# A change to a kernel

A Trainium2 kernel in raw Bass. Each change is traced through the code before it is run; then its result is given, and at the end why.

## The inputs

From the reference program:

~~~python
D_MODEL = 1024
BATCH = 1
SEQ = 256
DEPTH = 1
HEAD_DIM = 64
SB_HEADS = 4
DSA_HEADS = 4
NSA_HEADS = 4
BRANCH_WIDTH = 4 * HEAD_DIM
IDX_HEADS = 4
IDX_DIM = 64
DSA_TOPK = 256
CMP_LEN = 32
CMP_STRIDE = 16
CMP_HIDDEN = 128
SEL_LEN = 64
SEL_TOPN = 16
WINDOW = 512
N_MEM = 256
MEM_HEADS = 4
MEM_HEAD_DIM = 64
D_FF = ((8 * D_MODEL + 3 * 256 - 1) // (3 * 256)) * 256
Q_BLOCK = 128
ROPE_THETA = 10000.0
RMS_EPS = 1e-6
FORCED_SCORE = 1e4
IN_SPLITS = (
    ('q_a', SB_HEADS * HEAD_DIM), ('k_a', SB_HEADS * HEAD_DIM), ('v_a', SB_HEADS * HEAD_DIM),
    ('q_b', DSA_HEADS * HEAD_DIM), ('k_b', HEAD_DIM), ('v_b', HEAD_DIM),
    ('q_idx', IDX_HEADS * IDX_DIM), ('k_idx', IDX_DIM), ('w_idx', IDX_HEADS),
    ('q_c', NSA_HEADS * HEAD_DIM), ('k_cmp', HEAD_DIM), ('v_cmp', HEAD_DIM),
    ('k_sel', HEAD_DIM), ('v_sel', HEAD_DIM), ('k_win', HEAD_DIM), ('v_win', HEAD_DIM),
    ('g_c', NSA_HEADS * 3),
    ('g_merge', 3 * D_MODEL),
)
FOX_HEADS = 8
def setup_inputs(seed=0):
    out = dict(first_inputs(seed))
    for name, value in second_inputs(seed + 1).items():
        if name != "x":
            out[name + "_2"] = value
    return out
def setup_inputs(seed=0):
    import zlib
    import numpy as np
    out = dict(_drawn_inputs(seed))
    spreads = {}
    factors = {'cmp_pos_k': 8.0,
     'cmp_pos_v': 3.814,
     'norm_mem_q': 8.0,
     'norm_mem_kv': 6.516,
     'q_norm_gain_2': 8.0,
     'k_norm_gain_2': 8.0,
     'fox_out_gain_2': 8.0,
     'ret_out_gain_2': 8.0}
    for name, (base, spread) in spreads.items():
        noise = np.random.default_rng([zlib.crc32(name.encode()), seed]).standard_normal(out[name].shape)
        drawn = base * np.exp(spread * noise) if base else spread * noise
        out[name] = __import__('jax').numpy.asarray(drawn.astype(out[name].dtype))
    for name, factor in factors.items():
        out[name] = (out[name] * factor).astype(out[name].dtype)
    return out
~~~

## The kernel

This version passes the check below. Parts that the changes do not touch are left out, as marked.

~~~python
from contextlib import ExitStack
import numpy as np
import concourse.bass as bass
from concourse import mybir
F32 = mybir.dt.float32
F32R = mybir.dt.float32r
ALU = mybir.AluOpType
ACT = mybir.ActivationFunctionType
X = mybir.AxisListType.X
P = 128
T = 256
NT = T // P
# ... lines 13 to 73 left out
def plan():
# ... lines 75 to 82 left out
    for i in range(2, 16):
        blocks += [("mlp_in", i), ("mlp_out", i - 2)]
    blocks += [("mlp_out", 14), ("mlp_out", 15)]
    where = {b: s for s, b in enumerate(blocks)}
    table, raw, split_to, round_to = [], [], [0], [0]
    def add(*step):
        table.append(step)
    def split(upto):
        rounds(upto)
        while split_to[0] <= min(upto, len(blocks) - 1):
            add("residue", split_to[0])
            split_to[0] += 1
# ... lines 95 to 105 left out
    def block(*b, evac_now=True, ahead=True, hidden_first=False, between=None):
# ... lines 107 to 120 left out
        if evac_now and b[0] not in ("up", "out", "mem_o", "ffn_out", "out2", "mlp_out"):
# ... lines 122 to 210 left out
    steps([("scores", 4), ("scores", 5), ("topk", 0, 3), ("turn_o", 0)])
    block("gate", 6, ahead=False, between=[("cmp_scores",), ("rounds", "gate", 8)])
    steps([("turn_p", 4), ("turn_p", 5), ("scores", 6), ("scores", 7)])
    block("gate", 7, ahead=False, between=[("pv", 4), ("pv", 5), ("turn_cmp_p",), ("split", "gate", 8), ("topk", 1, 0), ("turn_qk", 6)])
    steps([("turn_p", 6), ("turn_p", 7), ("scores", 8), ("scores", 9), ("topk", 1, 1), ("split", "gate", 9)])
    block("gate", 8, ahead=False, evac_now=False, between=[("cmp_pv",), ("o_group", 1)])
    steps([("rounds", "gate", 10), ("pv", 6), ("pv", 7), ("turn_p", 8), ("turn_p", 9), ("scores", 10), ("scores", 11)])
    evac(where["gate", 8])
    steps([("split", "gate", 10), ("topk", 1, 2)])
    block("gate", 9, ahead=False, evac_now=False, between=[("pv", 8), ("pv", 9)])
    steps([("rounds", "gate", 11), ("turn_p", 10), ("turn_p", 11), ("scores", 0), ("scores", 1)])
    evac(where["gate", 9])
    steps([("split", "gate", 11), ("topk", 1, 3)])
    block("gate", 10, ahead=False, evac_now=False, between=[("pv", 10), ("pv", 11)])
    steps([("rounds", "up", 0), ("turn_p", 0), ("turn_p", 1), ("scores", 2), ("scores", 3)])
# ... lines 226 to 228 left out
    steps([("rounds", "up", 2), ("turn_p", 2), ("turn_p", 3)])
# ... lines 230 to 234 left out
    split(where["out", 0])
    add("merge", 1, 2), add("merge", 1, 3)
    block("up", 1, ahead=False)
    rounds(where["out", 1])
    add("merge", 2, 0), add("merge_sum", 0), add("merge", 2, 1), add("merged_lo", 0)
    add("merge", 2, 2), add("merge", 2, 3), add("merge_sum", 1)
    split(where["out", 1])
    add("merged_lo", 1)
    rounds(where["out", 2])
    add("merge_sum", 2), add("merge_sum", 3)
    add("merged_lo", 2), add("merged_lo", 3)
    block("out", 0)
    block("out", 1)
    for c in range(4):
        add("u_split", 1, c)
        add("ssq", 1, c)
    sum_squares(1)
    block("out", 2)
    block("out", 3, ahead=False, between=[("ssq_cols", 1), ("rstd", 1), ("diag", 1), ("split", "mem_q")])
    residual(0, 2)
    block("mem_k", ahead=False, evac_now=False)
    sum_squares(2)
    split(where["mem_v",])
    add("rstd_row", 1)
    evac(where["mem_k",])
    block("mem_q", ahead=False, between=[("split", "mem_o")])
    add("ssq_cols", 2), add("rstd", 2)
    rounds(where["ffn_in", 0])
    add("mem_v", 0)
    for u in range(12, 16):
# ... lines 265 to 270 stand in the diff
    split(where["ffn_in", 0])
    add("pv", 12), add("pv", 13)
    add("o_mem", 0)
    add("pv", 14), add("pv", 15)
    add("o_mem", 1)
    add("turn_mem", 0), add("turn_mem", 1)
    split(where["ffn_in", 1])
    block("mem_o", ahead=False)
    residual(1, 3)
    parts = {"first": table}
    table = parts["ffn"] = []
    block("ffn_in", 0, evac_now=False, ahead=False)
    sum_squares(3)
    split(where["ffn_in", 2])
    block("ffn_in", 1, evac_now=False, ahead=False, between=[("ssq_cols", 3), ("rstd", 3), ("diag", 3)])
    split(where["ffn_in", 3])
    add("rstd_row", 3)
    evac(where["ffn_in", 0])
    evac(where["ffn_in", 1])
    for i in range(1, 11):
        block("ffn_in", 2 * i)
        if i == 1:
            add("hidden", hidden.pop(0))
            add("c_act")
            add("weigh_cols")
        if 2 <= i <= 9:
            more_ada()
        block("ffn_in", 2 * i + 1)
        if 2 <= i <= 9:
# ... lines 300 to 312 left out
    after = {0: [], 1: [("rope2", 0)], 2: [("diag", 4)], 3: [("rstd_row", 4), ("rope2", 1)],
# ... lines 314 to 319 left out
             11: [("ret_pv", 2), ("ret_pv", 3), ("scores", 16), ("scores", 17), ("o_group", 8)],
             12: [("turn_p", 16), ("turn_p", 17), ("scores", 18), ("scores", 19), ("mix", 0, 0)]}
    inside = {10: [("turn_fox", i) for i in range(4)], 11: [("turn_fox", i) for i in range(4, 8)]}
    for j in range(13):
        if j:
            block("proj2", j, between=inside.get(j))
        for step in after.get(j, ()):
            add(*step)
        if j in (4, 6, 10, 11):
            more_ada()
    block("proj2", 13, between=[("pv", 16), ("pv", 17)])
    steps([("turn_p", 18), ("turn_p", 19), ("scores", 20), ("scores", 21), ("mix_scale", 0, 0)])
    block("proj2", 14, between=[("pv", 18), ("pv", 19)])
    steps([("turn_p", 20), ("turn_p", 21), ("scores", 22), ("scores", 23), ("mix_scale", 0, 1), ("mix_tanh", 0),
           ("mix_gate", 0, 0), ("ada_bias", 12, 20), ("mod", 1)])
    block("proj2", 15, between=[("pv", 20), ("pv", 21), ("mix_gate", 0, 1), ("mix", 1, 0)])
    steps([("turn_p", 22), ("turn_p", 23), ("mix_scale", 1, 0)])
    block("proj2", 16, ahead=False, between=[("pv", 22), ("pv", 23), ("turn_mixed", 2), ("turn_mixed", 3),
                                                 ("rounds", "out2", 3)])
    steps([("mix_tanh", 1), ("mix", 1, 1), ("split", "out2", 3), ("mix_gate", 1, 0), ("rounds", "out2", 0)])
    block("out2", 2, ahead=False)
    steps([("mix_scale", 1, 1), ("mix_gate", 1, 1), ("split", "out2", 0)])
    block("out2", 3, ahead=False, between=[("rounds", "out2", 1), ("turn_mixed", 0), ("turn_mixed", 1)])
    steps([("split", "out2", 1), ("shift", 1)])
    block("out2", 0, ahead=False)
    block("out2", 1, ahead=False)
    split(where["mlp_in", 0])
    rounds(where["mlp_in", 1])
    residual(3, 6)
    split(where["mlp_in", 1])
    table = parts["mlp"] = []
    block("mlp_in", 0, evac_now=False, ahead=False)
    sum_squares(6)
    split(where["mlp_in", 2])
# ... lines 354 to 361 stand in the diff
        block("mlp_in", i, evac_now=False, ahead=i > 2)
        if i == 2:
            rounds(where["mlp_in", 3])
            evac(where["mlp_in", 2])
            add("hidden", where["mlp_in", 1])
            split(where["mlp_in", 3])
        if i == 5:
            add("u_norm", 6, 6), add("u_norm", 6, 7)
        rounds(where["mlp_out", i - 1])
        if i > 2:
            evac(where["mlp_in", i])
        block("mlp_out", i - 2)
        add("hidden", where["mlp_in", i])
        if i < 5:
            add("u_norm", 6, 2 * i - 4), add("u_norm", 6, 2 * i - 3)
        if 7 <= i < 11:
            more_ada()
        if i == 12:
            add("ada_bias", 20, 24)
    block("mlp_out", 14)
    block("mlp_out", 15)
    for c in range(4):
        add("residual", 4, c)
    return parts, blocks, where, raw
UNITS = [("b", t, hp) for t in range(NT) for hp in range(2)] + [("c", t, h) for t in range(NT) for h in range(4)]
UNITS += [("mem", t, hp) for t in range(NT) for hp in range(2)] + [("fox", t, hp) for t in range(NT) for hp in range(4)]
GROUP = {"b": lambda t: 2, "c": lambda t: 3 + t, "mem": lambda t: 5 + 5 * t, "fox": lambda t: 6 + t}
UNIT_ENDS = {7: 3, 11: 4, 3: 2, 19: 6, 23: 7}
RSTD_ORDER = {0: 0, 1: 1, 2: 2, 3: 3, 5: 4, 4: 5, 6: 6}
RESIDUAL = {2: "out", 3: "mem_o", 5: "ffn_out", 6: "out2"}
ROW_SLOT = {0: 0, 1: 1, 3: 2, 5: 0, 4: 1, 6: 2}
EXP_ORDER = {u: 4 + n for n, u in enumerate([4, 5, 6, 7, 8, 9, 10, 11, 0, 1, 2, 3] + list(range(12, 24)))}
PV_ORDER = {u: n if u < 16 else n + RH for u, n in EXP_ORDER.items()}
PV_RET = EXP_ORDER[16]
# ... lines 396 to 421 left out
def weight_stream(w):
# ... lines 423 to 433 left out
    of = dict(
# ... lines 435 to 442 left out
        mlp_out=lambda j: whole_rows(w["w_mlp_out_2"][0], j), ada=ada,
# ... lines 444 to 450 left out
def two_blocks_kernel(nc, d, stream, consts_dram, out_dram):
    parts, blocks, where, raw_order = plan()
    table = [step for part in parts.values() for step in part]
    with ExitStack() as ctx:
# ... lines 455 to 457 left out
        def sem(name):
            if name not in names:
                names[name] = ctx.enter_context(nc.semaphore(name))
            return names[name]
# ... lines 462 to 545 left out
        o_mem = work[:, 0:NT * 256].rearrange("p (t c) -> p t c", t=NT)
# ... lines 547 to 558 left out
        def shaped(flat, what, s=None):
            kind = what[0]
            if kind in ("up", "out", "ffn_out", "out2", "mlp_out", "mem_o"):
# ... lines 562 to 579 left out
        turn_of = {"stream": 0, "score": 0, "turn": 0}
        POOL = {"stream": (0, 1), "score": (4, 5), "turn": (6, 7)}
# ... lines 582 to 585 left out
        def free(ins, key):
            return ins.then_inc(freed[lease[key][0]], 1)
# ... lines 588 to 610 left out
        def prob_of(u):
            return masked[:, u - 14, :] if u in (14, 15) else prob[:, EXP_ORDER[u] % 2, :]
        def prob_t_of(u):
            return work[:, 512 * (u - 12):512 * (u - 11)] if u in (14, 15) else prob_t[:, EXP_ORDER[u] % 2, :]
# ... lines 615 to 620 left out
        def _(pe):
            def claim(key, bank):
                if bank in POOL:
                    turn_of[bank] ^= 1
                    bank = POOL[bank][turn_of[bank]]
                if uses[bank]:
                    pe.wait_ge(freed[bank], uses[bank])
                uses[bank] += 1
                lease[key] = (bank, fills[bank] + 1, uses[bank])
                stay_warm(banks[bank], IDLE.get(key, 0))
                return banks[bank]
# ... lines 632 to 660 left out
            def by_token(s, key, bank, x_hi, x_lo, n, ready=None, cut=None):
                ps = banks[lease[key][0]] if cut else claim(key, bank)
# ... lines 663 to 675 left out
            def by_feature(s, key, bank, x_hi, x_lo, ready=None, cut=None, wide=0):
                ps = banks[lease[key][0]] if cut else claim(key, bank)
# ... lines 678 to 696 left out
            def accumulate(s, cut, group, x_hi, x_lo, k0, first, last_one):
# ... lines 698 to 700 left out
                for c in half(4, cut):
                    key = (group, c)
                    ps = claim(key, bank_of(c)) if first and key not in lease else banks[bank_of(c)]
# ... lines 704 to 716 left out
            def take(s, cut=None):
                kind, j = blocks[s][0], blocks[s][-1]
                key = ("block", s)
                if kind == "proj2" and PROJ2_BLOCKS[j][0] == FF:
                    ps = claim(key, "stream")
# ... lines 722 to 724 left out
                elif kind == "proj" and j == 8:
                    ps = claim(key, "stream")
# ... lines 727 to 739 left out
                elif kind == "mem_k":
                    last = by_feature(s, key, "score", mem_t_hi, mem_t_lo, split_of(1))
                elif kind == "mem_q":
                    last = by_feature(s, key, 1, u_hi, u_lo, split_of(2), cut)
                elif kind == "ffn_in":
                    last = by_feature(s, key, j if j < 2 else "score", u_hi, u_lo, split_of(3) if j == 0 else None, cut, 7 if j in (2, 4, 7) else 0)
# ... lines 746 to 749 left out
                else:
                    if kind == "out":
                        if j == 0:
                            claim((kind, 0), 0)
                        pe.wait_ge(sem("merged_split"), j + 1)
                        args = (merged_hi, merged_lo, 2 * j, j == 0, j == 3)
                    elif kind == "out2":
                        wait_evacuated(pe, ("turn_mixed", j))
                        part = mixed[:, int(j < 2)]
                        args = (part[:, 0], part[:, 1], 2 * (j % 2), j == 2, j == 1)
                    elif kind == "mem_o":
                        claim((kind, 0), 0)
                        for t in range(NT):
                            wait_evacuated(pe, ("turn_mem", t))
                        args = (mem_t_hi, mem_t_lo, 0, True, True)
                    else:
                        n = 11 if kind == "ffn_out" else 16
                        pe.wait_ge(sem("hidden_ready"), 2 * j + 2 if kind == "ffn_out" else 22 + j + 1)
                        args = (hid_hi, hid_lo, 2 * (j % 2), j == 0, j == n - 1)
                    last, key = accumulate(s, cut, kind, *args)
                    if not args[4] and cut != 0:
                        used_at[s] = ("block_used", sum(x[0] == "block_used" for x in used_at.values()) + 1)
                        last.then_inc(sem("block_used"), 1)
                        return
                if cut == 0:
                    return
                fill(last, key)
                used_at[s] = (key,)
                used_at[PROJ2_0] = (("shift", 5),)
            def mlp_in(s, j, cut):
                if j >= RAW_MLP:
                    if j == RAW_MLP:
# ... lines 782 to 788 stand in the diff
                    return
                w_hi, w_lo = weights(s)
                keys = [("mlp", j, m) for m in range(2)]
                if j == 0:
                    outs = [claim(keys[m], MLP_BANK[0][m]) for m in range(2)]
                    pe.wait_ge(sem("shift_lo"), KD + 1)
                    for k in range(KD):
                        pe.wait_ge(sem("raw6_lo"), k + 1)
                        for m in range(2):
                            f = slice(m * P, m * P + P)
                            last = step([outs[m][:, 0:T + 2]], k, ([(w_hi[:, k, f], w_lo[:, k, f])],
                                                                   [(wide_hi[:, k, 0:T + 2], wide_lo[:, k, 0:T + 2])]))
                            if k == KD - 1:
                                fill(last, keys[m])
                else:
                    for m in half(2, cut):
                        out = claim(keys[m], MLP_BANK[j if j < 4 else 3 * (j % 2)][m])
                        f = slice(m * P, m * P + P)
                        fill(product(out[:, 0:T + 2], [
                            (w_hi[:, k, f], w_lo[:, k, f], wide_hi[:, k, 0:T + 2], wide_lo[:, k, 0:T + 2]) for k in range(KD)]),
                            keys[m])
                if cut != 0:
                    used_at[s] = (keys[1],)
            def mem_v(i):
                s = where["mem_v",]
                key = ("block", s)
                if i == 0:
                    claim(key, 0)
                ps = banks[0]
                w_hi, w_lo = weights(s)
# ... lines 819 to 826 left out
            def up(s, j, cut):
                w_hi, w_lo = weights(s)
                x_hi, x_lo = (turned_hi, turned_lo) if j == 0 else (u_hi[:, 2 * j:, :], u_lo[:, 2 * j:, :])
                for c in half(4, cut):
                    ps = claim(("up", j, c), c)
# ... lines 832 to 853 left out
            def raw_product(n, k):
                s = PROJ2_0
                key, other = ("block", s), ("shift", n)
                if k == 0:
                    raw_banks[n] = claim(key, "stream"), claim(other, "stream")
# ... lines 859 to 873 left out
            def ssq_cols(n, c=None):
                ps = banks[lease["ssq_cols", n][0]] if c else claim(("ssq_cols", n), "turn")
# ... lines 876 to 891 left out
            def rstd_row(n):
                ps = claim(("rstd_row", n), "turn")
# ... lines 894 to 896 left out
            def turn_qk(i):
                ps = claim(("turn_qk", i), "turn")
# ... lines 899 to 914 left out
            def turn_tail():
                ps = claim(("turn_tail",), "turn")
# ... lines 917 to 921 left out
            def stick(hd):
                ps = claim(("stick", hd), "score")
# ... lines 924 to 930 left out
            def suffix(hd):
                pe.wait_ge(sem("softplus_ready"), hd + 1)
                ps = claim(("suffix", hd), "turn")
# ... lines 934 to 938 left out
            def pv_stick(hd):
                pe.wait_ge(sem("exp_done"), hd + 1)
                if hd == 0:
                    claim(("o", 0), O_BANK[0])
# ... lines 943 to 950 left out
            def index(t):
                n = P * (t + 1)
                for i in range(2):
                    ps = claim(("index", t, i), "score")
# ... lines 955 to 961 left out
                    fill(last, ("index", t, i))
            def turn_cmp(i):
                ps = claim(("turn_cmp", i), "turn")
                if i == 0:
                    pe.wait_ge(sem("rope_done"), 3)
                else:
                    wait_evacuated(pe, ("block", where["proj", 7]))
                c = (KCMP, VCMP)[i]
                for t in range(NT):
                    last = nc.tensor.transpose(ps[0:HD, t * P:t * P + P], proj[:, t, c:c + HD], ident)
                fill(last, ("turn_cmp", i))
            def cmp_product(i, part):
                key = ("cmp_hidden", i)
                w = shaped(raw_ready(pe, ("cmp_w1", i)), ("cmp_w1", i))
                ps = banks[lease[key][0]] if part else claim(key, "turn")
                pe.wait_ge(sem("cmp_in_ready"), i + 1)
                x = cmp_in[:, i, :].rearrange("p (k n) -> p k n", k=16)
                for k in half(16, part):
                    last = nc.tensor.matmul(ps[:, 0:16], w[:, k, :], x[:, k, :], start=(k == 0), stop=(k == 15))
                if part:
                    fill(last, key)
            def cmp_kv():
                pe.wait_ge(sem("cmp_hid_ready"), 1)
                pe.wait_ge(sem("w2_loaded"), 16 * 3)
                ps = claim(("cmp_kv",), "turn")
                nc.tensor.matmul(ps[:, 0:NC], w2k[:, :, :].rearrange("p a b -> p (a b)"), hid_k[:, :],
                                 start=True, stop=True)
                fill(nc.tensor.matmul(ps[:, HD:2 * HD], hid_v[:, :, :].rearrange("p a b -> p (a b)"), w2v[:, :],
                                      start=True, stop=True), ("cmp_kv",))
# ... lines 991 to 997 stand in the diff
                        at = 16 * (4 * t + 2 * m)
                        last = nc.tensor.matmul(ps[:, at:at + 32], qk_t[:, S_QC + m, t * P:t * P + P], both,
                                                start=True, stop=True)
                fill(last, ("cmp_scores",))
            def turn_cmp_p():
                pe.wait_ge(sem("cmp_p_ready"), 1)
                ps = claim(("turn_cmp_p",), "turn")
                for t in range(NT):
                    last = nc.tensor.transpose(ps[:, t * P:t * P + P], cmp_in[:, 0, t * P:t * P + P], ident)
                fill(last, ("turn_cmp_p",))
            def cmp_pv():
                wait_evacuated(pe, ("turn_cmp_p",))
                ps = claim(("o", 1), O_BANK[1])
                for t in range(NT):
                    last = nc.tensor.matmul(ps[:, t * T:t * T + T], cmp_in[:, 1, t * P:t * P + P], vc_bd,
                                            start=True, stop=True)
                fill(last, ("o", 1))
            def scores(u):
                kind, t, i = UNITS[u]
                n = T if kind == "mem" else P * (t + 1)
                tok = slice(t * P, t * P + P)
                if u == 4:
                    wait_evacuated(pe, ("turn_qk", 3))
                if u == 0:
                    wait_evacuated(pe, ("turn_qk", 6))
                if u == 12:
                    wait_evacuated(pe, ("block", where["mem_q",]))
                    wait_evacuated(pe, ("block", where["mem_k",]))
                if u == 16:
                    for c in range(8):
                        wait_evacuated(pe, ("turn_fox", c))
                ps = claim(("scores", u), {14: 1, 15: 2}.get(u, "score"))
                if kind == "c":
                    r = slice(HD * (i % 2), HD * (i % 2) + HD)
                    last = nc.tensor.matmul(ps[:, 0:2 * n].rearrange("p (s n) -> p s n", s=2),
                                            qk_t[r, S_QC + i // 2, tok], qk_t[r, S_KSW:S_KSW + 2, 0:n],
                                            start=True, stop=True)
                else:
                    for m in range(2):
                        r = slice(HD * i, HD * i + HD)
                        if kind == "b":
                            q, k = qk_t[r, S_QB + m, tok], qk_t[r, S_KB, 0:n]
                        elif kind == "mem":
                            q, k = qm_t[r, m, tok], km_t[r, m, :]
                        else:
                            q, k = fox_t[0:AUG, 2 * i + m, tok], fox_t[0:AUG, FH + 2 * i + m, 0:n]
                        last = nc.tensor.matmul(ps[:, m * n:m * n + n], q, k, start=True, stop=True)
                fill(last, ("scores", u))
# ... lines 1046 to 1052 stand in the diff
                fill(last, ("turn_p", u))
            def pv(u):
                kind, t, i = UNITS[u]
                keys = NT if kind == "mem" else t + 1
                g = GROUP[kind](t)
                if ("o", g) not in lease:
                    claim(("o", g), O_BANK[g])
                if u == 12:
                    wait_evacuated(pe, ("block", where["mem_v",]))
                if u == 16:
                    wait_evacuated(pe, ("block", where["proj2", PROJ2_LAST[FV]]))
                wait_evacuated(pe, ("turn_p", u))
                for m in range(2):
                    at = HD * {"b": 4 * t + 2 * i + m, "c": 2 * i + m, "mem": 4 * t + 2 * i + m, "fox": 2 * i + m}[kind]
                    for kt in range(keys):
                        c = HD * (2 * i + m)
                        v = {"b": lambda: proj[:, kt, VB:VB + HD],
                             "c": lambda: proj[:, kt, (VSEL, VWIN)[m]:(VSEL, VWIN)[m] + HD],
                             "mem": lambda: vm[:, kt, HD * (i + 2 * m):HD * (i + 2 * m) + HD],
                             "fox": lambda: proj2[:, kt, FV + c:FV + c + HD]}[kind]()
                        p = prob_t_of(u)[:, (m * keys + kt) * P:(m * keys + kt + 1) * P]
                        last = nc.tensor.matmul(banks[O_BANK[g]][:, at:at + HD], p, v,
                                                start=(kt == 0), stop=(kt == keys - 1))
                last.then_inc(sem("pv_done"), 1)
            def turn_o(c):
                if c < 2:
                    wait_evacuated(pe, ("o", 2 * c))
                else:
                    pe.wait_ge(sem("branch_c_done"), NT)
                ps = claim(("turn_o", c), "turn")
                for m in range(2):
                    for t in range(NT):
                        x = o_rows[:, t, 256 * c + m * P:256 * c + m * P + P]
                        last = nc.tensor.transpose(ps[:, m * T + t * P:m * T + t * P + P], x, ident)
                fill(last, ("turn_o", c))
            def turn_mem(t):
                wait_evacuated(pe, ("o", GROUP["mem"](t)))
                ps = claim(("turn_mem", t), "turn")
                for m in range(2):
                    last = nc.tensor.transpose(ps[:, m * P:m * P + P], o_mem[:, t, m * P:m * P + P], ident)
                fill(last, ("turn_mem", t))
            def forget():
                ps = claim(("forget",), "turn")
                wait_evacuated(pe, ("block", where["proj2", FF_BLOCK]))
                for t in range(NT):
                    last = nc.tensor.transpose(ps[:, FH * t:FH * t + FH], logit_t[:, t * P:t * P + P],
                                               ident[0:FH, 0:FH])
                fill(last, ("forget",))
            def forget_sum():
                ps = claim(("forget_sum",), "turn")
                pe.wait_ge(sem("log_f_ready"), 1)
                nc.tensor.matmul(ps[:, 0:FH], cst("prefix"), soft[:, 0, :], start=True, stop=True)
                nc.tensor.matmul(ps[:, FH:2 * FH], cst("prefix"), soft[:, 1, :], start=True, stop=False)
                fill(nc.tensor.matmul(ps[:, FH:2 * FH], ones[:, :], soft[:, 0, :], start=False, stop=True),
# ... lines 1107 to 1113 stand in the diff
                        last = nc.tensor.transpose(ps[0:AUG, m * T + t * P:m * T + t * P + P],
                                                   aug[:, t, i // 4, hd, :], ident)
                fill(last, ("turn_fox", i))
            def turn_ret(i):
                ps = claim(("turn_ret", i), "turn")
                pe.wait_ge(sem("rope2_done"), 1 + i // 2)
                for m in range(2):
                    c = (RQ, RK)[i // 2] + RD * (2 * (i % 2) + m)
                    for t in range(NT):
                        last = nc.tensor.transpose(ps[:, m * T + t * P:m * T + t * P + P],
                                                   proj2[:, t, c:c + RD], ident)
                fill(last, ("turn_ret", i))
            def ret_scores(hd):
                if hd == 0:
                    for i in range(4):
                        wait_evacuated(pe, ("turn_ret", i))
                ps = claim(("ret_scores", hd), "score")
                q, k = ret_t[:, hd, :], ret_t[:, RH + hd, :]
                nc.tensor.matmul(ps[:, 0:T], k[:, 0:P], q, start=True, stop=True)
                fill(nc.tensor.matmul(ps[:, T:T + P], k[:, P:T], q[:, P:T], start=True, stop=True),
                     ("ret_scores", hd))
            def ret_pv(hd):
                wait_evacuated(pe, ("ret_scores", hd))
                if hd == 0:
                    claim(("o", 8), O_BANK[8])
                    claim(("o", 9), O_BANK[9])
                    wait_evacuated(pe, ("block", where["proj2", PROJ2_LAST[RV]]))
                w, c = prob[:, hd % 2, :], RV + RD * hd
                o0, o1 = (banks[O_BANK[8 + t]][:, RD * hd:RD * hd + RD] for t in range(NT))
# ... lines 1143 to 1146 left out
            def turn_mixed(c):
                ps = claim(("turn_mixed", c), "turn")
# ... lines 1149 to 1155 left out
            run(dict(block=take, mem_v=mem_v, raw=raw_product, ssq_cols=ssq_cols, rstd_row=rstd_row, turn_qk=turn_qk, turn_tail=turn_tail, stick=stick, suffix=suffix,
                     pv_stick=pv_stick, index=index, turn_cmp=turn_cmp, cmp_product=cmp_product, cmp_kv=cmp_kv,
                     cmp_scores=cmp_scores, turn_cmp_p=turn_cmp_p, cmp_pv=cmp_pv, scores=scores, turn_p=turn_p,
                     pv=pv, turn_o=turn_o, turn_mem=turn_mem, forget=forget, forget_sum=forget_sum,
                     turn_fox=turn_fox, turn_ret=turn_ret, ret_scores=ret_scores, ret_pv=ret_pv,
                     turn_mixed=turn_mixed))
        @block.scalar
        def _(act):
# ... lines 1164 to 1300 left out
            def suffix(hd):
                act.wait_ge(sem("stick_summed"), hd + 1)
                nc.scalar.activation(prob[:, hd % 2, 0:3 * P], masked[:, hd % 2, 0:3 * P], ACT.Exp) \
                    .then_inc(sem("exp_done"), 1)
# ... lines 1305 to 1321 left out
            def cmp_scores():
# ... lines 1323 to 1328 left out
            def scores(u):
                kind, t, _ = UNITS[u]
                n, q = T if kind == "mem" else P * (t + 1), EXP_ORDER[u]
# ... lines 1332 to 1335 left out
                if kind == "mem":
                    src, by = wait_filled(act, ("scores", u)), mem_scale[:, t:t + 1]
# ... lines 1338 to 1341 left out
                last.then_inc(sem("exp_done"), 1)
            def turn_p(u):
                kind, t, _ = UNITS[u]
                n, q = 2 * P * (NT if kind == "mem" else t + 1), EXP_ORDER[u]
                if u in (12, 13):
                    return
                ps = wait_filled(act, ("turn_p", u))
# ... lines 1349 to 1352 left out
                free(nc.scalar.copy(prob_t_of(u)[:, 0:n], ps[:, 0:n]), ("turn_p", u))
# ... lines 1354 to 1374 left out
            def turn_fox(i):
                ps = wait_filled(act, ("turn_fox", i))
                free(nc.scalar.copy(fox_t[0:AUG, 2 * i:2 * i + 2, :],
                                    ps[0:AUG, :].rearrange("p (m n) -> p m n", m=2)), ("turn_fox", i))
# ... lines 1379 to 1387 left out
            run({"first_round": first_round, "round_half": round_half, "round": round_block, "evac": evac, "ssq": ssq, "u_split": u_split,
# ... lines 1389 to 1391 left out
                 "cmp_kv": cmp_kv, "cmp_scores": cmp_scores, "turn_cmp_p": turn_cmp_p, "scores": scores,
                 "turn_p": turn_p, "turn_o": turn_o, "turn_mem": turn_mem, "turn_mixed": turn_mixed, "merge_sum": merge_sum,
                 "forget": forget, "turn_fox": turn_fox, "turn_ret": turn_ret, "mix_tanh": mix_tanh})
# ... lines 1395 to 1421 left out
        def _(dve):
# ... lines 1423 to 1488 left out
            def hidden(s):
# ... lines 1490 to 1498 left out
                elif kind == "mlp_in":
# ... lines 1500 to 1508 left out
                    if j >= 2:
                        wait_used(dve, where["mlp_out", j - 2])
# ... lines 1511 to 1643 left out
            def stick(hd):
# ... lines 1645 to 1648 left out
                if hd >= 2:
                    dve.wait_ge(sem("exp_done"), hd - 1)
# ... lines 1651 to 1653 left out
                nc.vector.engine_nop().then_inc(sem("stick_masked"), 1)
# ... lines 1655 to 1658 left out
            def suffix(hd):
# ... lines 1660 to 1664 left out
                free(nc.vector.engine_nop(), ("suffix", hd))
            def index(t):
# ... lines 1667 to 1669 left out
                score, x = sel_neg[:, t, 0:n], spare[:, 0:n]
                mask = cst("causal")[:, 2 * P - n:2 * P] if t == 0 else cst("causal")
                for i in range(2):
                    ps = wait_filled(dve, ("index", t, i))
                    for m in range(2):
# ... lines 1675 to 1681 left out
                        link(tt(score, x, mask if hd == 0 else score, ALU.add))
            def topk(t, part):
                n = P * (t + 1)
                score = sel_neg[:, t, 0:n]
                for _ in range(TOPK // 32):
                    link(nc.vector.max(best[:, :], score))
                    link(nc.vector.match_replace(score, best[:, :], score, TAKEN))
                if part == 3:
                    mask = cst("causal")[:, 2 * P - n:2 * P] if t == 0 else cst("causal")
                    link(ts(score, score, 2 * NEG, NEG, ALU.is_gt, ALU.mult))
                    link(tt(score, score, mask, ALU.add))
# ... lines 1693 to 1723 left out
            def cmp_scores():
                key = ("cmp_scores",)
# ... lines 1726 to 1753 left out
            def scores(u):
                kind, t, _ = UNITS[u]
                n, q = T if kind == "mem" else P * (t + 1), EXP_ORDER[u]
                key = ("scores", u)
                ps = wait_filled(dve, key)
                if kind == "mem":
                    if u == 12:
                        dve.wait_ge(sem("rstd_ready"), RSTD_ORDER[2] + 1)
                        link(ts(mem_scale[:, :], rstd[:, 2, :], SCALE, None, ALU.mult))
                    link(nc.vector.tensor_reduce(neg_max[:, u, :], ps[:, 0:2 * n].rearrange("p (s n) -> p s n", s=2),
                                                 X, ALU.max, negate=True))
                    ts(neg_max[:, u, :], neg_max[:, u, :], mem_scale[:, t:t + 1], None, ALU.mult) \
                        .then_inc(sem("max_ready"), 1)
                    return
                dve.wait_ge(sem("exp_done"), q - 1)
                dst = masked[:, q % 2, 0:2 * n].rearrange("p (s n) -> p s n", s=2)
                src = ps[:, 0:2 * n].rearrange("p (s n) -> p s n", s=2)
                mask = sel_neg[:, t, 0:n] if kind == "b" else cst("causal")[:, 2 * P - n:2 * P]
                free(stt(dst, src, 1.0 if kind == "fox" else SCALE, mask.unsqueeze(1).broadcast_to([P, 2, n]),
                         ALU.mult, ALU.add), key)
                wait_evacuated(dve, key)
                nc.vector.tensor_reduce(neg_max[:, u, :], dst, X, ALU.max, negate=True) \
                    .then_inc(sem("max_ready"), 1)
            def turn_p(u):
                if u in (12, 13):
                    ps = wait_filled(dve, ("turn_p", u))
                    free(nc.vector.tensor_copy(prob_t_of(u), ps[:, :]), ("turn_p", u))
            def inverse_den(u0, n):
                d = den[:, u0:u0 + n, :].rearrange("p u s -> p (u s)")
                r = rden[:, u0:u0 + n, :].rearrange("p u s -> p (u s)")
                link(nc.vector.reciprocal(r, d))
                return r
            def o_tile(dst, ps, r, t):
# ... lines 1787 to 1797 stand in the diff
                free(o_tile(o_mem[:, t, :], banks[lease[key][0]], r, t), key)
            def o_group(g):
                key = ("o", g)
                if g == 1:
                    ps = wait_filled(dve, key)
                    for t in range(NT):
                        last = tt(o_rows[:, t, 512:768].rearrange("p (h c) -> p h c", h=4),
                                  ps[:, t * 256:t * 256 + 256].rearrange("p (h c) -> p h c", h=4),
                                  over(cmp_d[:, 4 * t:4 * t + 4], HD), ALU.mult)
                    free(last, key)
                    return
                done = {0: 4, 3: 8, 4: 12, 2: 16, 8: 24, 6: 28, 7: 32}[g]
                dve.wait_ge(sem("pv_done"), done)
                if g in (0, 2, 8):
                    ps = banks[O_BANK[g]]
                if g == 0:
                    free(ts(o_rows[:, :, 0:256], ps[:, :].rearrange("p (t c) -> p t c", t=NT), 0.5, None, ALU.mult),
                         key)
                elif g in (3, 4):
                    t = g - 3
                    r = inverse_den(4 + 4 * t, 4)
                    link(tt(rden[:, 4 + 4 * t:8 + 4 * t, :], rden[:, 4 + 4 * t:8 + 4 * t, :],
                            gate_c[:, t, :, 1:3], ALU.mult))
                    x = spare.rearrange("p (m c) -> p m c", c=HD)
                    free(tt(x, banks[O_BANK[g]][:, :].rearrange("p (m c) -> p m c", c=HD), over(r, HD), ALU.mult),
                         key)
                    wait_evacuated(dve, key)
                    x = spare.rearrange("p (h s c) -> p h s c", h=4, s=2)
                    dst = o_rows[:, t, 512:768].rearrange("p (h c) -> p h c", h=4)
                    link(tt(dst, dst, x[:, :, 0, :], ALU.add))
# ... lines 1828 to 1835 left out
                elif g in (6, 7):
                    t = g - 6
                    if t == 0:
                        for c in range(8):
                            wait_evacuated(dve, ("turn_fox", c))
# ... lines 1841 to 1868 left out
            def residual(i, c):
                key = (("out", "mem_o", "ffn_out", "out2", "mlp_out")[i], c)
# ... lines 1871 to 1951 left out
            def forget_sum():
# ... lines 1953 to 1958 left out
                nc.vector.engine_nop().then_inc(sem("aug_ready"), 1)
# ... lines 1960 to 1982 left out
                        wait_evacuated(dve, ("o", 8 + i))
                        squares(ret_rows[i], proj2[:, i, FQ:FQ + 512], fstat[:, 2, RH * i:RH * i + RH], RD, i == 1)
                else:
                    wait_evacuated(dve, ("o", 6 + t))
                    squares(fox_rows[t], proj2[:, t, FK:FK + 512], fstat[:, 3 + t, 0:FH], HD)
            def mix_scale(part, t):
                i = 3 + t if part else 2
                n = HD if part else RD
                dve.wait_ge(sem("head_rstd"), i + 1)
                x = fox_rows[t] if part else ret_rows[t]
                r = fstat[:, i, 0:FH] if part else fstat[:, i, RH * t:RH * t + RH]
                heads_x = x.rearrange("p (h c) -> p h c", c=n)
                link(tt(heads_x, heads_x, over(r, n), ALU.mult))
                gain = out_gain[:, 0:512] if part else out_gain[:, 512:1024]
                link(stt(x, x, 0.5 * float(np.sqrt(n)), gain, ALU.mult, ALU.mult))
            def mix_gate(part, t):
                dve.wait_ge(sem("mix_tanh"), 1 + part)
                x = fox_rows[t] if part else ret_rows[t]
                if part:
                    last = stt(x, proj2[:, t, FOG:FOG + 512], 1.0, x, ALU.add, ALU.mult)
                else:
                    th = proj2[:, t, RQ:RQ + 512]
                    link(stt(th, th, 1.0, proj2[:, t, RG:RG + 512], ALU.add, ALU.mult))
                    last = tt(x, x, th, ALU.mult)
                last.then_inc(sem("mix_done"), 1)
            run({"first_round": first_residue, "round_half": half_residue, "residue": residue, "evac": evac, "scale": scale, "hidden": hidden, "u_split": u_split,
                 "ssq_sum": ssq_sum, "rstd": rstd_of, "diag": diag_of, "u_norm": u_norm, "shift": shift,
                 "evac_raw": evac_raw, "turn_o": turn_o, "turn_mem": turn_mem,
                 "turn_mixed": turn_mixed, "weigh_cols": weigh_cols, "rope1": rope1, "stick": stick, "suffix": suffix,
# ... lines 2012 to 2018 stand in the diff
        @block.sync
        def _(sp):
            def load(dst, src, signal):
                sp.dma_start(dst, src).then_inc(sem(signal) if isinstance(signal, str) else signal, 16)
            half = NCOLS + KD * T // 2
            for i, n in enumerate((slice(0, half), slice(half, NCOLS + KD * T))):
                load(hx[:, n], d["x"][:, n], f"x{i}_loaded")
                for c in (2 * i, 2 * i + 1):
                    quarter = slice(512 * c, 512 * c + 512)
                    load(raw[:, 0, quarter], stream[0, :, quarter], f"first{c}_loaded")
            for i in range(2):
                n = slice(BLOCK // 2 * i, BLOCK // 2 * (i + 1))
                load(raw[:, 1, n], stream[1, :, n], f"half{i}_loaded")
            for i, what in enumerate(raw_order):
                if i >= RAW:
                    before = raw_order[i - RAW]
                    if before == ("split", 0):
                        sp.wait_ge(sem("first_lo"), 4)
                    elif before[0] == "split":
                        sp.wait_ge(sem("lo_ready"), before[1])
                    elif before[0] == "ada":
                        sp.wait_ge(sem("ada_ready"), before[1] + 1)
                    else:
                        wait_filled(sp, ("cmp_hidden", before[1]))
                b = blocks[what[1]] if what[0] == "split" else what
                n = KD * width(what[1]) if what[0] == "split" else BLOCK
                if i >= 2:
                    load(raw[:, i % RAW, 0:n], stream[i, :, 0:n], raw_loaded[i % RAW])
                if i == 2:
# ... lines 2048 to 2067 left out
            for c in range(4):
                two = slice(2 * c, 2 * c + 2)
                wait_evacuated(sp, ("mlp_out", c))
# ... lines 2071 to 2094 left out
~~~

## The check

Each version is built for the chip and then run in the instruction-level simulator with its race detector on. The run must end, and the outputs must be finite and agree with the reference within bounds. A version can fail by a data race, a semaphore race, a deadlock, NaN or inf, wrong values, a read of memory that it has not written, or a refusal by the build. The simulator fills memory that was never written with NaN and refuses most reads of bytes that still belong to an earlier tile.

## Change 1, to the kernel above

~~~diff
--- before.py
+++ after.py
@@ -265,6 +265,7 @@
         add("scores", u)
     add("mem_v", 1)
     add("mem_v", 2)
+    add("scores_read")
     evac(where["mem_v",])
     for u in range(12, 16):
         add("turn_p", u)
@@ -354,8 +355,8 @@
     block("mlp_in", 1, evac_now=False, ahead=False, between=[("ssq_cols", 6), ("rstd", 6), ("diag", 6)])
     rounds(where["mlp_out", 0])
     add("rstd_row", 6)
+    split(where["mlp_out", 0])
     evac(where["mlp_in", 0])
-    split(where["mlp_out", 0])
     add("hidden", where["mlp_in", 0])
     evac(where["mlp_in", 1])
     for i in range(2, 16):
@@ -782,7 +783,7 @@
                         pe.wait_ge(sem("u6_lo"), KD)
                     key = ("block", s)
                     last = by_feature(s, key, MLP_BANK[3 * (j % 2)][0], u_hi, u_lo, None, cut,
-                                      {7: 5, 9: 7, 11: 3}.get(j, 0))
+                                      7 if j in (6, 9) else 0)
                     if cut != 0:
                         fill(last, key)
                         used_at[s] = (key,)
@@ -991,7 +992,7 @@
             def cmp_scores():
                 wait_evacuated(pe, ("cmp_kv",))
                 wait_evacuated(pe, ("turn_qk", 2))
-                ps = claim(("cmp_scores",), "score")
+                ps = claim(("cmp_scores",), 3)
                 both = kc_bd[:, :, :].rearrange("p a n -> p (a n)")
                 for t in range(NT):
                     for m in range(2):
@@ -1046,7 +1047,7 @@
             def turn_p(u):
                 kind, t, _ = UNITS[u]
                 keys = NT if kind == "mem" else t + 1
-                ps = claim(("turn_p", u), "turn")
+                ps = claim(("turn_p", u), "score" if u in (14, 15) else "turn")
                 pe.wait_ge(sem("exp_done"), EXP_ORDER[u] + 1)
                 for i in range(2 * keys):
                     last = nc.tensor.transpose(ps[:, i * P:i * P + P], prob_of(u)[:, i * P:i * P + P], ident)
@@ -1107,7 +1108,7 @@
                      ("forget_sum",))
             def turn_fox(i):
                 pe.wait_ge(sem("aug_ready"), 2 + i // 4)
-                ps = claim(("turn_fox", i), "turn")
+                ps = claim(("turn_fox", i), "score" if i % 4 > 1 else "turn")
                 for m in range(2):
                     hd = (2 * i + m) % FH
                     for t in range(NT):
@@ -1787,11 +1788,15 @@
                 return tt(dst.rearrange("p (m i c) -> p i m c", m=2, i=2),
                           ps[:, t * 256:t * 256 + 256].rearrange("p (i m c) -> p i m c", i=2, m=2),
                           over(r[:, 4 * t:4 * t + 4].rearrange("p (i m) -> p i m", i=2), HD), ALU.mult)
+            def scores_read():
+                for u in (12, 13):
+                    dve.wait_ge(sem("exp_done"), EXP_ORDER[u] + 1)
+                    free(nc.vector.engine_nop(), ("scores", u))
             def o_mem_(t):
                 dve.wait_ge(sem("pv_done"), 18 + 2 * t)
                 r = rden[:, 12:16, :].rearrange("p u s -> p (u s)")
                 if t == 0:
-                    for u in range(12, 16):
+                    for u in (14, 15):
                         free(nc.vector.engine_nop(), ("scores", u))
                     inverse_den(12, 4)
                 key = ("o", GROUP["mem"](t))
@@ -2012,7 +2017,7 @@
                  "index": index, "topk": topk, "turn_cmp": turn_cmp, "cmp_hidden": cmp_hidden, "cmp_hid": cmp_hid,
                  "cmp_scores": cmp_scores, "gates_c": gates_c_, "turn_cmp_p": turn_cmp_p, "scores": scores, "turn_p": turn_p,
                  "o_group": o_group, "merge": merge, "merge_sum": merge_sum, "merged_lo": merged_lo_, "residual": residual,
-                 "o_mem": o_mem_,
+                 "o_mem": o_mem_, "scores_read": scores_read,
                  "final_norm": final_norm, "ada": ada, "ada_bias": ada_bias, "mod": modulation,
                  "fox_square": fox_square, "fox_norm": fox_norm, "forget": forget, "log_f": log_f, "forget_sum": forget_sum,
                  "rope2": rope2, "ret_scores": ret_scores, "mix": mix, "mix_scale": mix_scale, "mix_gate": mix_gate})
~~~

### Trace

1. The diff in order.
   - `plan`: `add("scores_read")` goes after `mem_v 2`, before `evac(where["mem_v",])`.
   - `plan`: `split(where["mlp_out", 0])` moves ahead of `evac(where["mlp_in", 0])`.
   - `mlp_in`: the last argument of `by_feature` changes from {7:5, 9:7, 11:3} to 7 for j in (6, 9).
   - `cmp_scores`: claims bank 3 instead of pool "score" (4, 5).
   - `turn_p`: units 14 and 15 claim "score" instead of "turn" (6, 7).
   - `turn_fox`: i = 2, 3, 6, 7 claim "score".
   - Vector side: new `scores_read` frees the banks of scores 12 and 13, `o_mem_` frees only 14 and 15, and the name is registered.

2. Unit numbers. `UNITS` gives b = 0..3, c = 4..11, mem = 12..15, fox = 16..23. `EXP_ORDER` gives 4..11 for units 4..11, 12..15 for 0..3, then 16, 17, 18, 19 for 12, 13, 14, 15. So `scores_read` waits for `exp_done` >= 17 and >= 18.

3. Is that wait enough to release the bank of scores 12? Readers are the vector `tensor_reduce` and the scalar exponentials. The reduce precedes `ts(neg_max...)`, which raises `max_ready`, and it stands earlier in the same vector queue. The scalar `scores` ends with `last.then_inc(sem("exp_done"), 1)`. Only the scalar engine is seen to raise `exp_done`, and the Trainium skill states that its queue is strict FIFO. Value 17 is therefore reached by unit 12's last exponential, 18 by unit 13's. The increment of `freed` sits on an `engine_nop`, which the skill's Vector page says reaches the engine; it follows the satisfied wait. Both readers are finished by then.

4. Is each bank freed once per use? Formerly `for u in range(12, 16)` in `o_mem_` freed all four. Now (12, 13) in `scores_read` and (14, 15) in `o_mem_`: still four frees, none doubled. Had the old range stayed, `freed` would run one ahead. Closed by `for u in (14, 15):`.

5. Which banks do `turn_p` 14 and 15 get? After scores 12 and 13, scores 14 and 15 go to banks 1 and 2 by `{14: 1, 15: 2}`, and `mem_v` uses bank 0. No "score" claim falls between. With `turn_of[bank] ^= 1`, `turn_p` 14 takes the bank of scores 12, and `turn_p` 15 that of scores 13. With n uses so far, the claim waits `freed >= n`, met by the `scores_read` nop. Under the old freeing point in `o_mem_`, which waits `pv_done` 18, this would be a cycle; pv 14 needs `turn_p` 14. The new step breaks it, since it depends only on `exp_done`.

6. Can `scores_read` itself hang? In the table, scores 12..15 come before it on all engines. The vector `scores` for mem units raises `max_ready` without waiting for `exp_done` and returns. The scalar `scores` needs the filled bank and that maximum; its further waits in 1332 to 1335 are left out. The block is held up only before `evac mem_v`, and the printed PE path for scores 12..15 waits for `mem_q` and `mem_k`, whose evacuations stand earlier. `mem_v` evacuation is needed by pv 12, later. No printed cycle.

7. Who empties `turn_p` 14 and 15? The vector version acts on (12, 13) only; the scalar version copies for the others through `wait_filled(act, ("turn_p", u))` and `free(..., ("turn_p", u))`, both resolved by lease. The scalar read of bank 4 or 5 follows the fill. The old vector and scalar readers of scores 12 and 13 ended before the transpose wrote. The free by the vector engine and the next by the scalar engine are ordered by claim, fill and wait. `pv` uses `wait_evacuated(pe, ("turn_p", u))`, again by lease. The next "score" claims, `ffn_in` j = 2 onward, wait on those scalar frees, which stand earlier in the table.
   The transposes fill 4 x 128 = 512 fp32 columns, one whole bank. That fits.

8. `cmp_scores` in bank 3. Highest column: t = 1, m = 1 gives at = 96, end 128. What may hold bank 3? The `O_BANK` table and `bank_of` are left out. Group ("o", 0) has been evacuated, because `turn_o 0` stands before the gate 6 block and does `wait_evacuated(pe, ("o", 2 * c))`. ("o", 1) is claimed in `cmp_pv`, group 3 in pv 4, and the `up` blocks claim bank c = 3 only later. If one of those is bank 3, its claim waits for the `cmp_scores` release, whose vector and scalar steps stand earlier in the table. Claim counts `uses[bank]` for integer banks too, so overlap turns into a wait and not a collision. Consumers start from `key = ("cmp_scores",)`; the rest of their body is left out.

9. Pool rotation. Removing one "score" claim flips later parity. Each later claim still waits on the claim two back in the pool. First trip: scores 6 now waits for scores 4 instead of scores 5, and the vector step frees scores 4 with its `stt`. No printed reader names bank 4 or 5 directly apart from the pool. Parity closes as harmless there.

10. `turn_fox`. i = 0, 1 turn; 2, 3 score; 4, 5 turn; 6, 7 score. i = 2 and 3 wait for the last two "score" uses before block 10; the lines placing `ret_scores` (314 to 319) are left out. `ret_pv` waits for the release of the `ret_scores` banks. i = 6 waits for the second-last use, at worst i = 2 or a `ret_scores`, whose consumer stands earlier. The scalar copy frees by lease. Scores 16 and 17 then claim after all eight, and wait on scalar frees; `wait_evacuated(pe, ("turn_fox", c))` already demands those. The only columns used are 2 x 256 = 512. Closed.

11. Moved split. The block order ends mlp_in 0, mlp_in 1, mlp_in 2, mlp_out 0. `split(where["mlp_in", 2])` came before, so exactly one residue moves. Could it wait on a block whose product needs `evac mlp_in 0`? The newest PE block before it is mlp_in 1, which claims its own `MLP_BANK[1]` banks, and its PE step stands earlier. The rounding is done by `rounds(where["mlp_out", 0])` two steps above. The residue order and the raw order stay the same, as no other split is crossed; `lo_ready` keeps its sequence. So evacuation merely comes later, and PE waits for it at later claims.

12. The wide argument. `by_feature` (678 to 696) is left out, so its exact effect is not traced. The value 7 is already passed for j = 9 here and for `ffn_in` 2, 4, 7. For j = 6 it selects `MLP_BANK[0][0]`, claimed with `claim(key, bank)`; operands are `u_hi, u_lo`. If j = 6 is `RAW_MLP`, `pe.wait_ge(sem("u6_lo"), KD)` stands in front. If it is below `RAW_MLP`, the argument is not used. No printed line shows a fault; this remains a small uncertainty.

13. Registration. `"scores_read": scores_read` is in the vector dictionary; PE and scalar lack it, as they lack `merge` or `residual`, steps that the same table holds. A step without arguments already exists (`c_act`), so the call form is served.

14. Weighing. No fault found. The riskiest access is the PE transpose of `turn_p` 14 into the bank that scores 12 occupied, and it is closed by `dve.wait_ge(sem("exp_done"), EXP_ORDER[u] + 1)` followed by the free. Left open are the hidden bank tables and `by_feature`; the counted claims turn bank sharing into waits. The forecast is that the version passes.

Verdict before the run: it passes the check (chance of passing: 87 in 100).

### Result

The version passed the check. It also gave the right result on a Trainium2 chip.

## Why change 1 passed

A near version deadlocked:

~~~text
DeadlockException: Deadlock detected!
simulate(): machine quiescent with 26 timeline(s) still parked — deadlock:
  core 0 I-2030: parked on SemWait { wait: SyncWait { sync_type: semaphore, id: 112, ant_name: Some("bank4_freed"), wait_mode: sem_ge_imm, wait_value: Some(11), wait_reg: None }, receive_overhead_ns: 12 }
  core 0 I-7177: parked on SemWait { wait: SyncWait { sync_type: semaphore, id: 104, ant_name: Some("bank4_filled"), wait_mode: sem_ge_imm, wait_value: Some(12), wait_reg: None }, receive_overhead_ns: 4 }
[cut]
~~~

From that version to this one:

~~~diff
--- before.py
+++ after.py
@@ -266,4 +266,5 @@
     add("mem_v", 1)
     add("mem_v", 2)
+    add("scores_read")
     evac(where["mem_v",])
     for u in range(12, 16):
@@ -1108,5 +1109,5 @@
             def turn_fox(i):
                 pe.wait_ge(sem("aug_ready"), 2 + i // 4)
-                ps = claim(("turn_fox", i), "score" if i in (2, 3) else "turn")
+                ps = claim(("turn_fox", i), "score" if i % 4 > 1 else "turn")
                 for m in range(2):
                     hd = (2 * i + m) % FH
@@ -1788,9 +1789,13 @@
                           ps[:, t * 256:t * 256 + 256].rearrange("p (i m c) -> p i m c", i=2, m=2),
                           over(r[:, 4 * t:4 * t + 4].rearrange("p (i m) -> p i m", i=2), HD), ALU.mult)
+            def scores_read():
+                for u in (12, 13):
+                    dve.wait_ge(sem("exp_done"), EXP_ORDER[u] + 1)
+                    free(nc.vector.engine_nop(), ("scores", u))
             def o_mem_(t):
                 dve.wait_ge(sem("pv_done"), 18 + 2 * t)
                 r = rden[:, 12:16, :].rearrange("p u s -> p (u s)")
                 if t == 0:
-                    for u in range(12, 16):
+                    for u in (14, 15):
                         free(nc.vector.engine_nop(), ("scores", u))
                     inverse_den(12, 4)
@@ -2013,5 +2018,5 @@
                  "cmp_scores": cmp_scores, "gates_c": gates_c_, "turn_cmp_p": turn_cmp_p, "scores": scores, "turn_p": turn_p,
                  "o_group": o_group, "merge": merge, "merge_sum": merge_sum, "merged_lo": merged_lo_, "residual": residual,
-                 "o_mem": o_mem_,
+                 "o_mem": o_mem_, "scores_read": scores_read,
                  "final_norm": final_norm, "ada": ada, "ada_bias": ada_bias, "mod": modulation,
                  "fox_square": fox_square, "fox_norm": fox_norm, "forget": forget, "log_f": log_f, "forget_sum": forget_sum,
~~~

The tightest place is `turn_p` 14 claiming "score". Scores 12 and 13 hold banks 4 and 5; scores 14 and 15 sit in banks 1 and 2. So `turn_p` 14 and 15 want the banks of scores 12 and 13. `scores_read` releases them after `dve.wait_ge(sem("exp_done"), EXP_ORDER[u] + 1)`, that is 17 and 18. Nothing in that wait needs a later PE instruction, and `for u in (14, 15):` keeps one free per claim.

The near version has no such step: `o_mem_` frees all four only after `pv_done` 18. Sixteen increments come before unit 12, so pv 12 and pv 13 make 17 and 18. Both stand behind `turn_p` 14 in the PE program. PE waits for the free, the vector engine for `pv_done`, so neither moves.

The message fits. I-2030 is parked on `bank4_freed` at 11, likely PE's claim for `turn_p` 14. I-7177 is parked on `bank4_filled` at 12, likely the scalar copy of that same use, since a claim after 11 uses makes fill 12. The message does not name the pair.

The deciding rule comes from the code: `claim` waits for `freed[bank]` to reach `uses[bank]`, so a free must not depend on work queued behind the claim. The message shows a wait of that kind on bank 4.

The trace in hindsight. The forecast was right. Step 5 decided it, with steps 3 and 4 on the readers and the count of frees. Step 5 gives a wrong link: "pv 14 needs `turn_p` 14". The wait for 18 is met by pv 13; the cycle closes because pv 12 and 13 follow `turn_p` 14 in PE order. Step 11 is false in "The block order ends mlp_in 0, mlp_in 1, mlp_in 2, mlp_out 0"; it runs on to mlp_out 15.

Steps 3 and 6 rested on left-out scalar lines, step 8 on bank tables and consumer lines, step 12 on `by_feature` and `RAW_MLP`. The passing simulator run and the right chip result settle that none of these broke this version.

To carry over. When a claim moves to another bank pool, find the previous holder's free and check that its wait needs nothing queued behind the new claim on the same engine. When the free moves earlier, check that it still follows the last reader and happens once per claim.
